# Rotary-embedding product placement, next-head operand splitting, and the RMS statistics of the differential attention heads

A Trainium2 kernel in Tile, reviewed for correctness before it was run.

## The reference

~~~python
import math
import jax
import jax.numpy as jnp
from jax import lax
import numpy as np
D_MODEL = 1024
BATCH = 1
SEQ = 512
DEPTH = 2
HEAD_DIM = 64
BLOCK_Q = 128
ROPE_THETA = 10000.0
LN_EPS = 1e-5
N_SB_HEADS = D_MODEL // (2 * HEAD_DIM)
N_DSA_HEADS = D_MODEL // (2 * HEAD_DIM)
N_IDX_HEADS = 4
IDX_DIM = 64
DSA_TOPK_MAX = 256
N_DIFF_HEADS = D_MODEL // (2 * HEAD_DIM)
DIFF_DIM = HEAD_DIM
D_FF = ((-(-8 * D_MODEL // 3)) + 255) // 256 * 256
SB_W = N_SB_HEADS * HEAD_DIM
DSA_W = N_DSA_HEADS * HEAD_DIM
EVEN_SPLITS = (SB_W, SB_W, SB_W, DSA_W, HEAD_DIM, HEAD_DIM, N_IDX_HEADS * IDX_DIM, IDX_DIM, N_IDX_HEADS)
EVEN_IN = sum(EVEN_SPLITS)
EVEN_OUT = SB_W + DSA_W
DIFF_W = N_DIFF_HEADS * 2 * DIFF_DIM
N_EVEN = (DEPTH + 1) // 2
N_ODD = DEPTH // 2
ALPHA = (2 * DEPTH) ** 0.25
BETA = (8 * DEPTH) ** -0.25
kernel_name = 'hybrid_sb_dsa_diff_block'
F32 = jnp.float32
def layer_norm(x, g, b):
    x32 = x.astype(F32)
    mu = jnp.mean(x32, axis=-1, keepdims=True)
    var = jnp.mean(jnp.square(x32 - mu), axis=-1, keepdims=True)
    return ((x32 - mu) * lax.rsqrt(var + LN_EPS) * g.astype(F32) + b.astype(F32)).astype(x.dtype)
def rms_norm(x, g):
    x32 = x.astype(F32)
    ms = jnp.mean(jnp.square(x32), axis=-1, keepdims=True)
    return (x32 * lax.rsqrt(ms + LN_EPS) * g.astype(F32)).astype(x.dtype)
def rope_tables(positions, dim):
    inv = ROPE_THETA ** (-jnp.arange(0, dim, 2, dtype=F32) / dim)
    ang = positions.astype(F32)[..., None] * inv
    return jnp.cos(ang)[:, :, None, :], jnp.sin(ang)[:, :, None, :]
def apply_rope(t, cos, sin):
    t32 = t.astype(F32)
    half = t.shape[-1] // 2
    t1, t2 = t32[..., :half], t32[..., half:]
    return jnp.concatenate([t1 * cos - t2 * sin, t2 * cos + t1 * sin], axis=-1).astype(t.dtype)
def to_blocks(t):
    b, s = t.shape[:2]
    return t.reshape((b, s // BLOCK_Q, BLOCK_Q) + t.shape[2:]).swapaxes(0, 1)
def from_blocks(o):
    nb, b, bq = o.shape[:3]
    return o.swapaxes(0, 1).reshape((b, nb * bq) + o.shape[3:])
def stick_breaking_attention(q, k, v):
    s_len, d = q.shape[1], q.shape[-1]
    scale = d ** -0.5
    key_pos = jnp.arange(s_len)
    def block(args):
        qb, start = args
        z = jnp.einsum('bqhd,bshd->bhqs', qb, k, preferred_element_type=F32) * scale
        qpos = start + jnp.arange(BLOCK_Q)
        past = key_pos[None, :] < qpos[:, None]
        log_keep = jnp.where(past, jax.nn.log_sigmoid(-z), 0.0)
        suffix = lax.cumsum(log_keep, axis=3, reverse=True) - log_keep
        w = jnp.where(past, jnp.exp(jax.nn.log_sigmoid(z) + suffix), 0.0)
        return jnp.einsum('bhqs,bshd->bqhd', w.astype(v.dtype), v)
    starts = jnp.arange(s_len // BLOCK_Q) * BLOCK_Q
    return from_blocks(lax.map(block, (to_blocks(q), starts)))
def dsa_attention(q, k, v, q_idx, k_idx, w_idx):
    s_len, d = q.shape[1], q.shape[-1]
    topk = min(DSA_TOPK_MAX, s_len // 4)
    key_pos = jnp.arange(s_len)
    gather = jax.vmap(lambda t, i: t[i])
    def block(args):
        qb, qib, wb, start = args
        qpos = start + jnp.arange(BLOCK_Q)
        causal = key_pos[None, :] <= qpos[:, None]
        logits = jnp.einsum('bqhe,bse->bhqs', qib, k_idx, preferred_element_type=F32) * IDX_DIM ** -0.5
        score = jnp.einsum('bhqs,bqh->bqs', jax.nn.relu(logits), wb.astype(F32))
        score = jnp.where(causal[None], score, -jnp.inf)
        _, sel = lax.top_k(score, topk)
        valid = sel <= qpos[None, :, None]
        kg = gather(k, sel)
        vg = gather(v, sel)
        s = jnp.einsum('bqhd,bqkd->bhqk', qb, kg, preferred_element_type=F32) * d ** -0.5
        s = jnp.where(valid[:, None], s, -jnp.inf)
        p = jax.nn.softmax(s, axis=-1)
        return jnp.einsum('bhqk,bqkd->bqhd', p.astype(vg.dtype), vg)
    starts = jnp.arange(s_len // BLOCK_Q) * BLOCK_Q
    return from_blocks(lax.map(block, (to_blocks(q), to_blocks(q_idx), to_blocks(w_idx), starts)))
def diff_attention(q, k, v, lam):
    s_len, d = q.shape[1], q.shape[-1]
    key_pos = jnp.arange(s_len)
    def block(args):
        qb, start = args
        qpos = start + jnp.arange(BLOCK_Q)
        causal = key_pos[None, :] <= qpos[:, None]
        s = jnp.einsum('bqhcd,bshcd->bhcqs', qb, k, preferred_element_type=F32) * d ** -0.5
        p = jax.nn.softmax(jnp.where(causal, s, -jnp.inf), axis=-1)
        a = p[:, :, 0] - lam * p[:, :, 1]
        return jnp.einsum('bhqs,bshe->bqhe', a.astype(v.dtype), v)
    starts = jnp.arange(s_len // BLOCK_Q) * BLOCK_Q
    return from_blocks(lax.map(block, (to_blocks(q), starts)))
def even_mixer(h, cos, sin, w_in, w_out):
    b, s, _ = h.shape
    idx, acc = [], 0
    for width in EVEN_SPLITS[:-1]:
        acc += width
        idx.append(acc)
    q_sb, k_sb, v_sb, q_dsa, k_dsa, v_dsa, q_ix, k_ix, w_ix = jnp.split(h @ w_in, idx, axis=-1)
    o_sb = stick_breaking_attention(q_sb.reshape(b, s, N_SB_HEADS, HEAD_DIM),
                                    k_sb.reshape(b, s, N_SB_HEADS, HEAD_DIM),
                                    v_sb.reshape(b, s, N_SB_HEADS, HEAD_DIM))
    o_dsa = dsa_attention(apply_rope(q_dsa.reshape(b, s, N_DSA_HEADS, HEAD_DIM), cos, sin),
                          apply_rope(k_dsa[:, :, None], cos, sin)[:, :, 0],
                          v_dsa,
                          apply_rope(q_ix.reshape(b, s, N_IDX_HEADS, IDX_DIM), cos, sin),
                          apply_rope(k_ix[:, :, None], cos, sin)[:, :, 0],
                          w_ix * N_IDX_HEADS ** -0.5)
    o = jnp.concatenate([o_sb.reshape(b, s, SB_W), o_dsa.reshape(b, s, DSA_W)], axis=-1)
    return o @ w_out
def odd_mixer(h, cos, sin, w_in, lam_q1, lam_k1, lam_q2, lam_k2, subln_g, w_out, lambda_init):
    b, s, _ = h.shape
    q, k, v = jnp.split(h @ w_in, 3, axis=-1)
    q = apply_rope(q.reshape(b, s, 2 * N_DIFF_HEADS, DIFF_DIM), cos, sin).reshape(b, s, N_DIFF_HEADS, 2, DIFF_DIM)
    k = apply_rope(k.reshape(b, s, 2 * N_DIFF_HEADS, DIFF_DIM), cos, sin).reshape(b, s, N_DIFF_HEADS, 2, DIFF_DIM)
    v = v.reshape(b, s, N_DIFF_HEADS, 2 * DIFF_DIM)
    lam = (jnp.exp(jnp.sum(lam_q1.astype(F32) * lam_k1.astype(F32)))
           - jnp.exp(jnp.sum(lam_q2.astype(F32) * lam_k2.astype(F32))) + lambda_init)
    o = diff_attention(q, k, v, lam)
    o = rms_norm(o, subln_g) * (1.0 - lambda_init)
    return o.reshape(b, s, DIFF_W) @ w_out
def swiglu(h, w_gate, w_up, w_down):
    return (jax.nn.silu(h @ w_gate) * (h @ w_up)) @ w_down
def setup_inputs(seed: int = 0) -> dict:
    key = jax.random.key(seed)
    ks = jax.random.split(key, 24)
    def nrm(i, shape, scale):
        return jax.random.normal(ks[i], shape, F32) * scale
    return {
        'x': nrm(0, (BATCH, SEQ, D_MODEL), 1.0),
        'c': nrm(1, (BATCH, D_MODEL), 1.0),
        'positions': jnp.broadcast_to(jnp.arange(SEQ, dtype=jnp.int32), (BATCH, SEQ)),
        'w_mod': nrm(2, (DEPTH, D_MODEL, 6 * D_MODEL), 0.1 * D_MODEL ** -0.5),
        'b_mod': nrm(3, (DEPTH, 6 * D_MODEL), 0.01),
        'w_in_even': nrm(4, (N_EVEN, D_MODEL, EVEN_IN), D_MODEL ** -0.5),
        'w_out_even': nrm(5, (N_EVEN, EVEN_OUT, D_MODEL), BETA * EVEN_OUT ** -0.5),
        'w_in_odd': nrm(6, (N_ODD, D_MODEL, 3 * DIFF_W), D_MODEL ** -0.5),
        'lam_q1': nrm(7, (N_ODD, DIFF_DIM), 0.1),
        'lam_k1': nrm(8, (N_ODD, DIFF_DIM), 0.1),
        'lam_q2': nrm(9, (N_ODD, DIFF_DIM), 0.1),
        'lam_k2': nrm(10, (N_ODD, DIFF_DIM), 0.1),
        'subln_g': 1.0 + nrm(11, (N_ODD, 2 * DIFF_DIM), 0.02),
        'w_out_odd': nrm(12, (N_ODD, DIFF_W, D_MODEL), BETA * DIFF_W ** -0.5),
        'ln_mix_g': 1.0 + nrm(13, (DEPTH, D_MODEL), 0.02),
        'ln_mix_b': nrm(14, (DEPTH, D_MODEL), 0.02),
        'w_gate': nrm(15, (DEPTH, D_MODEL, D_FF), D_MODEL ** -0.5),
        'w_up': nrm(16, (DEPTH, D_MODEL, D_FF), D_MODEL ** -0.5),
        'w_down': nrm(17, (DEPTH, D_FF, D_MODEL), BETA * D_FF ** -0.5),
        'ln_ffn_g': 1.0 + nrm(18, (DEPTH, D_MODEL), 0.02),
        'ln_ffn_b': nrm(19, (DEPTH, D_MODEL), 0.02),
    }
def reference(x, c, positions, w_mod, b_mod, w_in_even, w_out_even, w_in_odd, lam_q1, lam_k1,
              lam_q2, lam_k2, subln_g, w_out_odd, ln_mix_g, ln_mix_b, w_gate, w_up, w_down,
              ln_ffn_g, ln_ffn_b):
    cos, sin = rope_tables(positions, HEAD_DIM)
    mod = jnp.einsum('bd,ldm->lbm', jax.nn.silu(c), w_mod) + b_mod[:, None, :]
    for i in range(DEPTH):
        sh_m, sc_m, g_m, sh_f, sc_f, g_f = [t[:, None, :] for t in jnp.split(mod[i], 6, axis=-1)]
        h = x * (1.0 + sc_m) + sh_m
        if i % 2 == 0:
            y = even_mixer(h, cos, sin, w_in_even[i // 2], w_out_even[i // 2])
        else:
            j = i // 2
            lambda_init = 0.8 - 0.6 * math.exp(-0.3 * i)
            y = odd_mixer(h, cos, sin, w_in_odd[j], lam_q1[j], lam_k1[j], lam_q2[j], lam_k2[j],
                          subln_g[j], w_out_odd[j], lambda_init)
        x = layer_norm(ALPHA * x + (1.0 + g_m) * y, ln_mix_g[i], ln_mix_b[i])
        h = x * (1.0 + sc_f) + sh_f
        y = swiglu(h, w_gate[i], w_up[i], w_down[i])
        x = layer_norm(ALPHA * x + (1.0 + g_f) * y, ln_ffn_g[i], ln_ffn_b[i])
    return x
_drawn_inputs = setup_inputs
def setup_inputs(seed=0):
    import zlib
    import numpy as np
    out = dict(_drawn_inputs(seed))
    spreads = {}
    factors = {'b_mod': 3.051,
     'lam_q1': 33.536,
     'lam_k1': 52.408,
     'lam_q2': 26.441,
     'lam_k2': 41.327,
     'subln_g': 23.43}
    for name, (base, spread) in spreads.items():
        noise = np.random.default_rng([zlib.crc32(name.encode()), seed]).standard_normal(out[name].shape)
        drawn = base * np.exp(spread * noise) if base else spread * noise
        out[name] = jnp.asarray(drawn.astype(out[name].dtype))
    for name, factor in factors.items():
        out[name] = (out[name] * factor).astype(out[name].dtype)
    return out
~~~

## The kernel before

This version passed the check below.

Parts that the change does not touch are left out, as marked.

~~~python
import math
from contextlib import ExitStack, nullcontext
import concourse.bass as bass
import concourse.tile as tile
from concourse import mybir
from concourse._compat import with_exitstack
F32 = mybir.dt.float32
F32R = mybir.dt.float32r
I32 = mybir.dt.int32
AF = mybir.ActivationFunctionType
OP = mybir.AluOpType
AX = mybir.AxisListType
PSUM = bass.MemoryType.PSUM
P = 128
S = 512
D = 1024
KT = D // P
EPS = 1e-5
ALPHA = 4.0 ** 0.25
NEG = -1e30
TAKEN = -3e38
LAMBDA_INIT = 0.8 - 0.6 * math.exp(-0.3)
TURN_AT = 6
SB_FILL = 1.0
DSA_FILL = 0.65
DIFF_FILL = 1.3
# ... lines 27 to 33 left out
SEGS = [(0, 6), (6, 6), (12, 6), (18, 4)]
HALF = [slice(0, S), slice(S, 2 * S)]
HALVES = [(0, 256), (256, 256)]
TWO_PI_A = 6.28125
TWO_PI_B = 0.0019350051879882812
TWO_PI_C = 3.019916050561733e-07
ROUND = 12582912.0
@with_exitstack
def hybrid_kernel(ctx, tc, x, c, positions, w_mod, b_mod, w_in_even, w_out_even, w_in_odd,
                  lam_q1, lam_k1, lam_q2, lam_k2, subln_g, w_out_odd, ln_mix_g, ln_mix_b,
                  w_gate, w_up, w_down, ln_ffn_g, ln_ffn_b, cst, out):
    nc = tc.nc
    pe, act, dve, pool, sp = nc.tensor, nc.scalar, nc.vector, nc.gpsimd, nc.sync
    cp = ctx.enter_context(tc.tile_pool(name="cp", bufs=1))
    sb = ctx.enter_context(tc.tile_pool(name="sb", bufs=1))
    ps = ctx.enter_context(tc.tile_pool(name="ps", bufs=1, space=PSUM))
    def T(tag, shape, dt, bufs, name=None):
        return sb.tile(shape, dt, tag=tag, name=name or tag, bufs=bufs)
    def acc(name="pp"):
        return ps.tile([P, S], F32, tag="pp", name=name, bufs=2)
    def bank(name="z"):
        return ps.tile([P, S], F32, tag="z", name=name, bufs=6)
    def wd(name, dt=F32):
        return T("wd", [P, S], dt, 5, name)
    def ab(name, dt=F32, n=1280):
        return T("ab", [P, 1280], dt, 5, name)[:, :n]
# ... lines 60 to 63 left out
    ct = cp.tile([P, P + 2], F32, name="ct")
    crow = cp.tile([KT, P], F32, name="crow")
# ... lines 66 to 68 left out
    inv_col, sign_col = ct[:, P:P + 1], ct[:, P + 1:P + 2]
    pos_i = wd("pos_i", I32)
    sp.dma_start(pos_i, bass.AP(tensor=positions.tensor, offset=positions.offset, ap=[[0, P], [1, S]]))
    vr1 = wd("vr1")
    sp.dma_start(vr1[:96, :P], b_mod.rearrange("l (k p) -> (l k) p", p=P))
    xa = [cp.tile([P, D], F32, name=f"xa{b}") for b in range(4)]
    vr2 = T("wm", [P, S], F32, 3, "vr2")
    for i, v in enumerate((ln_mix_g, ln_mix_b, ln_ffn_g, ln_ffn_b)):
        pool.dma_start(vr2[16 * i:16 * i + 16, :P], v.rearrange("l (k p) -> (l k) p", p=P))
    pool.dma_start(vr2[64:65, :P], subln_g)
    ct2 = T("wm", [P, S], F32, 3, "ct2")
    cst_r = cp.tile([P, 4, P], F32R, name="cst_r")
    ident_r, negtri_r, negones_r, bias_sb_r = (cst_r[:, i, :] for i in range(4))
    bias_c = cp.tile([P, S], F32, name="bias_c")
    ones_m = cp.tile([P, 32], F32, name="ones_m")
    dve.memset(ones_m, 1.0)
    mhalf = cp.tile([P, 32], F32, name="mhalf")
    dve.memset(mhalf, -0.5)
    cols1 = cp.tile([P, 96], F32, name="cols1")
    cols2 = cp.tile([P, 65], F32, name="cols2")
    sc_bc = cp.tile([P, KT, 32], F32, name="sc_bc")
    silu_c = cp.tile([P, KT], F32, name="silu_c")
# ... lines 91 to 105 left out
    modc = cp.tile([P, 2, 48], F32, name="modc")
    def mod_cols(pm, n, dst, bias):
        s = wd("mods")[:, :n]
        dve.transpose(s, pm)
        dve.tensor_add(dst, s.rearrange("p (m e) -> p m e", e=32)[:, :, 0], bias)
    def quads(t):
        return t.rearrange("k (m q p) -> k q m p", q=4, p=32)
    der = cp.tile([P, 18, KT], F32, name="der")
# ... lines 114 to 122 left out
    def mod_start(m, ts):
        pm = bank("pm")[:, :64]
        for k in range(KT):
            v = ts[k // 4][:, :, k % 4, :]
            for q in range(4):
                pe.matmul(pm[32 * q:32 * q + 32, :].rearrange("a (j p) -> a j p", j=2), lhsT=sc_bc[:, k, :],
                          rhs=v[:, :, 32 * q:32 * q + 32], start=(k == 0), stop=(k == KT - 1), skip_group_check=True)
        s = wd("mods")[:, :64]
        dve.transpose(s, pm)
        pair = lambda t: t.rearrange("p (j m) -> p j m", j=2)[:, :, m]
# ... lines 133 to 139 left out
    def h_start(m, px):
        t = r1("xt")
        s1, s2 = der[:, 12, m:m + 1], modc[:, 0, m:m + 1]
        act.activation(hh[m], px, AF.Identity, scale=s1, bias=s2)
        dve.tensor_scalar(t, px, s1, s2, op0=OP.mult, op1=OP.add)
        norm_done["h"] = dve.tensor_tensor(hl[m], t, hh[m], op=OP.subtract).ins
# ... lines 146 to 151 left out
    def mod_side(l, i, wide=False):
# ... lines 153 to 162 left out
        for h in range(2):
            a = T("wm", [P, S], F32, 3, "macc")
            for k0 in range(0, KT, n):
                while todo and len(ahead) < (2 if wide else 1):
                    ahead.append(load(*todo.pop(0), n))
                t = ahead.pop(0)
# ... lines 169 to 178 left out
            if i in (2, 5):
                r = rows[l, i][:, S * h:S * h + S]
                ah, al = (T("wm", [P, S], F32R, 3, n) if wide else wd(n, F32R) for n in ("mh", "ml"))
                act.activation(ah, a, AF.Copy)
                dve.tensor_tensor(al, a, ah, op=OP.subtract)
                pe.matmul(pm, lhsT=negones_r, rhs=ah, start=True, stop=False)
                pe.matmul(pm, lhsT=negones_r, rhs=al, start=False, stop=True)
                if not wide:
                    t = wd("pmc")
                    act.activation(t, pm, AF.Copy)
                    pm = t
                dve.scalar_tensor_tensor(r, r, 1.0, pm, op0=OP.add, op1=OP.subtract)
            else:
# ... lines 192 to 195 left out
                if not wide:
                    t = wd("pmc")
                    act.activation(t[:, :P], pm[:, :P], AF.Copy)
                    pm = t
# ... lines 200 to 269 left out
    ALL = slice(0, S)
# ... lines 271 to 279 left out
    def dense(tiles, ahead=False):
        later, tiles = None, iter(tiles)
        def fetch():
            t = next(tiles, None)
            return t and (split_w(t[0]), t[1], t[0].shape[-1])
        now = fetch()
        while now:
            ((wh, wl), use, n), then = now, None
            o = acc("po")
            for k in range(KT):
                mm3(o[:n], (wh[:, k, :], wl[:, k, :]), hk(k, ALL), k == 0, k == KT - 1)
                if k == 2 and later:
                    later()
                    later = None
                if k == 3 and ahead:
                    then = fetch()
                yield 0.65
            later = use(o)
            now = then if ahead else fetch()
        if later:
            later()
            yield 0.0
    turn_b = [None]
    def turn_last():
        if turn_b[0]:
            turn_b[0]()
            turn_b[0] = None
    def dense_first(tiles, halves, before=None, split=None):
        if split is None:
            split = split_k
        group = [(split(src), use, (acc if i < 1 else bank)("pf"), src.shape[-1]) for i, (src, use) in enumerate(tiles)]
        for c0, cn in halves:
            cs = slice(c0, c0 + cn)
            for k in range(KT):
                if k == TURN_AT:
                    turn_last()
                if before:
                    before(k)
                for w, use, o, n in group:
                    mm3(o[:n, cs], w[k], hk(k, cs), k == 0, k == KT - 1)
                yield 0.65 * len(group) * cn / S
        for _, use, o, n in group:
            later = use(o)
            if later:
                later()
    def proj_tokens(w, c0, evac, parts=((0, 1, 2, 3),), split=None):
        ws = []
        for kk in range(0, KT, 4):
            t = raw().rearrange("p (k m) -> p k m", m=S)
            sp.dma_start(t, w[P * kk:P * kk + 4 * P, c0:c0 + S].rearrange("(k p) m -> p k m", p=P))
            for k2 in range(0, 4, 2):
                ws += (split or split_k)(t[:, k2:k2 + 2, :])
        for part in parts:
            os = [bank("pv") for _ in part]
            for k in range(KT):
                if k == TURN_AT:
                    turn_last()
                for b, o in zip(part, os):
                    bs = slice(P * b, P * b + P)
                    mm3(o, hk(k, bs), ws[k], k == 0, k == KT - 1)
                yield 0.65 * len(part)
            for b, o in zip(part, os):
                evac(b, o)
    cos_t = cp.tile([P, S], F32, name="cos_t")
    sin_t = cp.tile([P, S], F32, name="sin_t")
    def rope_tables():
        ang, n = wd("ang"), wd("n")
        dve.tensor_copy(ang, pos_i)
        dve.tensor_scalar(ang, ang, inv_col, None, op0=OP.mult)
        yield
        for t, turn, add in ((sin_t, 0.0, 0.0), (cos_t, 0.25, math.pi / 2)):
            dve.tensor_scalar(n, ang, 1.0 / (2 * math.pi), turn, op0=OP.mult, op1=OP.add)
            dve.tensor_scalar(n, n, ROUND, None, op0=OP.add)
            yield
            dve.tensor_scalar(n, n, -ROUND, None, op0=OP.add)
            dve.scalar_tensor_tensor(t, n, -TWO_PI_A, ang, op0=OP.mult, op1=OP.add)
            yield
            dve.scalar_tensor_tensor(t, n, -TWO_PI_B, t, op0=OP.mult, op1=OP.add)
            yield
            dve.scalar_tensor_tensor(t, n, -TWO_PI_C, t, op0=OP.mult, op1=OP.add)
            yield
            if add:
                dve.tensor_scalar(t, t, add, None, op0=OP.add)
            dve.tensor_scalar(t, t, 3.1415925, -3.1415925, op0=OP.min, op1=OP.max)
            yield
    def rope_sines():
        for t in (sin_t, cos_t):
            last = act.activation(t, t, AF.Sin)
        dve.tensor_scalar(sin_t, sin_t, sign_col, None, op0=OP.mult)
        with tc.issue_after(last.ins):
            act.preload_act_table_set("natural_log_exp_and_others")
    def rope(dst, scale):
        def use(o):
            q = wd("rq")
            act.activation(q, o, AF.Copy, scale=scale)
            t = wd("rt")
            for p0 in range(0, P, 32):
                sp.dma_start(t[p0:p0 + 32, :], q[p0 ^ 32:(p0 ^ 32) + 32, :])
            dve.tensor_tensor(t, t, sin_t, op=OP.mult)
            pool.tensor_tensor(q, q, cos_t, op=OP.mult)
            dve.tensor_tensor(dst, q, t, op=OP.add)
            made.add(id(dst))
        return use
    def keep(dst, scale=1.0):
        def use(o):
            act.activation(dst, o, AF.Copy, scale=scale)
            made.add(id(dst))
        return use
    def partial(o, b, cs, grow, first):
        if grow is None:
            dve.tensor_tensor(xa[b][:, cs], xa[b][:, cs], o, op=OP.add)
            return
        t = wd("yt")[:, :cs.stop - cs.start]
        dve.tensor_tensor(t, o, grow[:, cs], op=OP.mult)
        if first:
            dve.scalar_tensor_tensor(xa[b][:, cs], xa[b][:, cs], ALPHA, t, op0=OP.mult, op1=OP.add)
        else:
            dve.tensor_tensor(xa[b][:, cs], xa[b][:, cs], t, op=OP.add)
    def ln_cols(i, g, b, sc, sh):
        G, B = der[:, 2 * i, :], der[:, 2 * i + 1, :]
        dve.scalar_tensor_tensor(G, sc, 1.0, g, op0=OP.add, op1=OP.mult)
        dve.scalar_tensor_tensor(B, sc, 1.0, b, op0=OP.add, op1=OP.mult)
        dve.tensor_tensor(B, B, sh, op=OP.add)
        return G, B
    def ln_rows(b):
        st = T("bst", [P, 2, 6], F32, 4)
        for h in range(2):
            dve.bn_stats(st[:, h, :], xa[b][:, HALF[h]])
        v = T("lnv", [P, 4], F32, 4)
        dve.bn_aggr(v[:, 0:2], st)
        norm_done["eps"] = dve.tensor_scalar(v[:, 1:2], v[:, 1:2], EPS, None, op0=OP.add).ins
        y = v[:, 2:3]
        norm_done["pow"] = pool.tensor_tensor(y, v[:, 1:2], mhalf[:, 0:1], op=OP.pow).ins
        return v[:, 0:1], y
    def ln_block(b):
        mu, r = ln_rows(b)
        norm_done["dve"] = dve.tensor_scalar(xa[b], xa[b], mu, r, op0=OP.subtract, op1=OP.mult).ins
    def turn(bs, cols, g, bb):
        G, B = cols
        n = P * len(bs)
        cs = slice(P * bs[0], P * bs[0] + n)
        if bs[0] == 0:
            new_h()
        per = S // n
        for m0 in range(0, KT, per):
            t = bank("tx")
            for m in range(m0, m0 + per):
                for j, b in enumerate(bs):
                    pe.transpose(t[:, n * (m - m0) + P * j:n * (m - m0) + P * j + P], xa[b][:, P * m:P * m + P], ident)
            for m in range(m0, m0 + per):
                tm = t[:, n * (m - m0):n * (m - m0) + n]
                act.activation(hh[m][:, cs], tm, AF.Identity, scale=G[:, m:m + 1], bias=B[:, m:m + 1])
                h = wd("hf")[:, :n]
                act.activation(h, tm, AF.Identity, scale=G[:, m:m + 1], bias=B[:, m:m + 1])
                last = (pool if m % 2 else dve).tensor_tensor(hl[m][:, cs], h, hh[m][:, cs], op=OP.subtract)
        norm_done["pool"] = last.ins
        if bs[-1] == 3:
            scaled.append((g, bb))
    scaled = []
    def residual():
        g, b = scaled.pop()
        g, b = row_of(g, "lng", ab("lng", n=D)), row_of(b, "lnb", ab("lnb", n=D))
        with after_norm("pool"):
            for blk in range(4):
                pool.tensor_tensor(xa[blk], xa[blk], g, op=OP.mult)
                pool.tensor_tensor(xa[blk], xa[blk], b, op=OP.add)
    def norm_to_h(cols, g, b):
        def after(blk, stage):
            if stage == 0:
                ln_block(blk)
            elif blk == 2:
                turn((0, 1), cols, g, b)
            elif blk == 3:
                turn_b[0] = lambda: turn((2, 3), cols, g, b)
        return after
    def rows_w(w, k0, nk, h):
        t = raw()[:, :nk * S].rearrange("p (k m) -> p k m", m=S)
        sp.dma_start(t, w[P * k0:P * k0 + P * nk, S * h:S * h + S].rearrange("(k p) m -> p k m", p=P))
        return t
    def down(w, k0, ops, grow, first):
        nk = len(ops)
        for h in range(2):
            os = [bank("pd") for _ in range(4)]
            for kk in range(0, nk, 2):
                if kk % 4 == 0:
                    t = rows_w(w, k0 + kk, min(4, nk - kk), h)
                wh, wl = split_w(t[:, kk % 4:kk % 4 + 2, :])
                for j in range(2):
                    for b in range(4):
                        bs = slice(P * b, P * b + P)
                        oh, ol = ops[kk + j]
                        mm3(os[b], (oh[:, bs], ol[:, bs]), (wh[:, j, :], wl[:, j, :]), kk + j == 0, kk + j == nk - 1)
                        yield 0.65
            for b in range(4):
                partial(os[b], b, HALF[h], grow, first)
    def down_beside(w, k0, ops, grow, first):
# ... lines 476 to 485 left out
    def down_lead(w, k0, ops, lead=4, gate=None):
        ws, os = {}, {}
        for h in range(2):
            t = rows_w(w, k0, 4, h)
            for kk in range(0, 4, 2):
                tt = t[:, kk:kk + 2, :]
                if gate is not None:
                    pool.tensor_tensor(tt, tt, gate[:, HALF[h]].unsqueeze(1).to_broadcast([P, 2, S]), op=OP.mult)
                wh, wl = split_w(tt)
                for j in range(2):
# ... lines 496 to 518 left out
    def ffn(l, grow, after):
        pend = None
        for si, (f0, nf) in enumerate(SEGS):
# ... lines 522 to 534 left out
            for f2 in range(f0, f0 + nf, 2):
# ... lines 536 to 538 left out
                for j in range(2):
                    js = slice(P * j, P * j + P)
                    g = wd("sg")
                    tiles += [(tg[:, :, js], gate_use(g)), (tu[:, :, js], up_use(g))]
                if si == 0 and f2 == 0:
                    yield from dense_first(tiles, HALVES, None, split_first)
                else:
                    yield from dense(tiles)
                if si == 0 and f2 == f0 + 2:
                    residual()
            if pend:
# ... lines 550 to 552 left out
    W = w_in_even[0]
# ... lines 554 to 556 left out
    vd = cp.tile([P, 4, 64], F32, name="vd")
    wix = cp.tile([P, 4, 4], F32, name="wix")
# ... lines 559 to 566 left out
    for k0, k1 in ((0, 2), (2, 4), (4, 8)):
        for b in range(4):
            sp.dma_start(xa[b][:, P * k0:P * k1], x[0, P * b:P * b + P, P * k0:P * k1])
        for v, c0 in first_w:
            sp.dma_start(v[:, k0:k1, :], W[P * k0:P * k1, c0:c0 + v.shape[2]].rearrange("(k p) m -> p k m", p=P))
        for m in range(k0 + 1, min(k1 + 1, KT)):
            mts[m] = mod_load(m)
            if m == 5:
                sp.dma_start(ct2, cst[:, P + 2:5 * P + 2])
    beside_k = {}
    def key_and(dst, n, name):
        def use(o):
            a = beside_k[name] = ab(name, n=S)
            act.activation(a[:64 + n, :], o[:64 + n, :], AF.Copy)
            t = wd("rt")
            for p0 in (0, 32):
                sp.dma_start(t[p0:p0 + 32, :], a[p0 ^ 32:(p0 ^ 32) + 32, :])
            dve.tensor_tensor(t[:64, :], t[:64, :], sin_t[:64, :], op=OP.mult)
            q = wd("rq")
            pool.tensor_tensor(q[:64, :], a[:64, :], cos_t[:64, :], op=OP.mult)
            dve.tensor_tensor(dst[:64, :], q[:64, :], t[:64, :], op=OP.add)
            sp.dma_start(dst[64:, :], dst[:64, :])
            made.add(id(dst))
        return use
    def first_products():
# ... lines 592 to 611 left out
        for k in range(KT):
# ... lines 613 to 621 left out
            for i, (src, use, ws, o, n) in enumerate(group):
                if i == 0 and k < KT - 1:
                    mod_start(k + 1, mts[k + 1])
                    h_start(k + 1, h_turn(k + 1))
# ... lines 626 to 636 left out
    def index_scores():
# ... lines 638 to 644 left out
        for i in range(3, 0, -1):
# ... lines 646 to 650 left out
            for hd in range(4):
                pb = 64 * (hd % 2)
                o = bank("ix")[:, :n]
                pe.matmul(o, lhsT=qix[hd // 2][pb:pb + 64, P * i:P * i + P], rhs=kix[pb:pb + 64, :n], start=True, stop=True)
                t = wd("ixr")[:, :n]
                act.activation(t, o, AF.Relu)
                dve.scalar_tensor_tensor(sc, t, wix[:, i, hd:hd + 1], sc, op0=OP.mult, op1=OP.add)
                if hd % 2:
                    yield
    def top_keys():
        for i in range(3, 0, -1):
            sc = scores[i]
            for r in range(16):
                top = T("top8", [P, 8], F32, 2)
                dve.max(out=top, in_=sc)
                dve.match_replace(out=sc, in_to_replace=top, in_values=sc, imm_value=TAKEN)
                yield
# ... lines 668 to 675 left out
    def put_o(hp, o):
        a, b = r1("o_h", F32R), r1("o_l", F32R)
        if hp < 7:
            t = wd("ot")
            act.activation(t, o, AF.Copy)
            act.activation(a, t, AF.Copy)
            pool.tensor_tensor(b, t, a, op=OP.subtract)
        else:
            act.activation(a, o, AF.Copy)
            dve.tensor_tensor(b, o, a, op=OP.subtract)
        oT[hp] = (a, b)
    STRIP = ((0, 0, 0, 512), (1, 0, 512, 384), (2, 0, 1024, 256), (1, 384, 896, 128))
    SPAN = ((0, 0, 512), (1, 512, 1024), (2, 1024, 1280))
    def sb_heads(qk):
        Z, WT = {}, {}
        def scores_of(h):
# ... lines 692 to 700 left out
            for i, a, b in SPAN:
                zi, e, l = z[i][:, :b - a], slice(a, b), wd("l")[:, :b - a]
                act.activation(l, zi, AF.Abs)
                act.activation(l, l, AF.Exp, scale=-1.0)
                act.activation(l, l, AF.Ln, bias=1.0)
                dve.scalar_tensor_tensor(l, zi, 0.0, l, op0=OP.max, op1=OP.add)
                dve.tensor_copy(hi[:, e], l)
                pool.tensor_tensor(lo[:, e], l, hi[:, e], op=OP.subtract)
            WT[h] = hi, lo
            return 4.3 if h > 5 else 2.3
# ... lines 711 to 744 left out
    def masked(e, nm, z, m):
        dve.tensor_tensor_reduce(out=e, in0=z, in1=m, scale=-1.0, scalar=3e38, op0=OP.add, op1=OP.min, accum_out=nm)
    def both_scores(zs, q, k, cs, n):
        terms = ((0, 0), (0, 1), (1, 0))
# ... lines 749 to 752 left out
    def transposed(e, i, eng):
        n = P * (i + 1)
        t = bank("tp")
        for s in range(i + 1):
            turned[0] = pe.transpose(t[:, P * s:P * s + P], e[:, P * s:P * s + P], ident).ins
        a = wd("pt")
        if eng is act:
            act.activation(a[:, :n], t[:, :n], AF.Copy)
# ... lines 761 to 763 left out
    def pipeline(units, stages, tail):
        st = [{} for _ in units]
        last = max(lag for _, lag in stages)
        for t in range(len(units) + last):
            for f, lag in stages:
# ... lines 769 to 773 left out
    def dsa_heads(qd, kd):
        O, Q, K = {}, {}, []
# ... lines 776 to 784 left out
        def one(u, st):
            hp, i = u
            if hp == 0 and i == 0:
                halves_of(0)
            if i == 2 and hp < 3:
                halves_of(hp + 1)
            n = P * (i + 1)
# ... lines 792 to 796 left out
            for j, z in enumerate(zs):
                nm = T("nm", [P, 1], F32, 8)
                masked(es[j], nm, z, maskb[i])
                act.activation(es[j], es[j], AF.Exp, scale=-1.0, bias=nm, accum_out=ss[:, j:j + 1])
            dve.reciprocal(rr, ss)
            for j in range(2):
# ... lines 803 to 818 left out
                put_o(4 + hp, o)
            return 0.3 * (i + 1)
        yield from pipeline([(hp, i) for hp in range(4) for i in range(4)], ((one, 0), (two, L1), (three, L1 + 1)), TAIL1)
    qk_sb += [(r1("q_sb"), r1("k_sb")) for _ in range(3)]
    def even_rest():
        def qk_tiles():
            for hp in range(1, 4):
                if hp < 3:
                    t = [load_cols(W, c0 + P * hp, P * hp) for c0 in (0, 512)]
                js = slice(P * (hp == 3), P * (hp == 3) + P)
                yield t[0][:, :, js], keep(qk_sb[hp][0], 0.125)
                yield t[1][:, :, js], keep(qk_sb[hp][1])
        yield from dense(chain(qk_tiles(), col_tiles(W, 1536, [rope(q, 0.125) for q in qd])), True)
    def late(n, g):
        for _ in range(n):
            yield
        yield from g
    topk = late(2, chain(index_scores(), top_keys()))
    drain(beside(proj_tokens(W, 1024, evac_v), topk, 1))
    rest = beside(even_rest(), topk, 1)
    got_rows = []
    def mods_even():
        yield from mod_side(0, 2)
        got_rows.append(0)
        yield from mod_side(0, 3)
        yield from mod_side(0, 4)
    mods0 = mods_even()
    rest = beside(rest, mods0, 4)
    weave(beside(sb_heads(qk_sb), mods0, 1), rest, SB_FILL)
    for _ in topk:
        pass
    def even_fill(rest):
        yield from rest
        while not got_rows:
            next(mods0)
        yield from beside(down_beside(w_out_even[0], 0, oT[:4], rows[0, 2], True), mods0, 2)
        drain(mods0)
    rest = even_fill(rest)
    weave(dsa_heads(qd, kd), rest, DSA_FILL)
    drain(rest)
    cols = ln_cols(0, cols2[:, 0:8], cols2[:, 16:24], mcol(0, 4), mcol(0, 3))
    drain(down_last(w_out_even[0], 4, oT[4:], rows[0, 2], norm_to_h(cols, ln_mix_g[0], ln_mix_b[0]), LEAD1))
    cols1c = []
    def mods_ffn0():
        yield from mod_side(0, 5, True)
        yield from mod_side(1, 0, True)
        yield from mod_side(1, 1, True)
        yield from mod_side(1, 3, True)
        yield from mod_side(1, 4, True)
        yield from mod_side(1, 2, True)
    mods = mods_ffn0()
    def after_ffn0(blk, stage):
        if not cols1c:
            drain(mods)
            cols1c.append(norm_to_h(ln_cols(1, cols2[:, 32:40], cols2[:, 48:56], mcol(1, 1), mcol(1, 0)), ln_ffn_g[0], ln_ffn_b[0]))
        cols1c[0](blk, stage)
    drain(beside(ffn(0, lambda: rows[0, 5], after_ffn0), late(10, mods), 4))
    W = w_in_odd[0]
    lam = cp.tile([P, 8], F32, name="lam")
    lam_in = wd("lam_in")[:, :256].rearrange("p (a b) -> p a b", b=64)
    for i, v in enumerate((lam_q1, lam_k1, lam_q2, lam_k2)):
        sp.dma_start(lam_in[:, i, :], bass.AP(tensor=v.tensor, offset=v.offset, ap=[[0, P], [1, 64]]))
    for i in range(2):
        pr = wd("lam_p")[:, :64]
        dve.tensor_tensor(pr, lam_in[:, 2 * i, :], lam_in[:, 2 * i + 1, :], op=OP.mult)
        dve.tensor_reduce(lam[:, i:i + 1], pr, axis=AX.X, op=OP.add)
        act.activation(lam[:, 2 + i:3 + i], lam[:, i:i + 1], AF.Exp)
    dve.tensor_tensor(lam[:, 4:5], lam[:, 2:3], lam[:, 3:4], op=OP.subtract)
    dve.tensor_scalar(lam[:, 5:6], lam[:, 4:5], LAMBDA_INIT, None, op0=OP.add)
    dve.tensor_scalar(lam[:, 6:7], lam[:, 5:6], -1.0, None, op0=OP.mult)
    lam_n = lam[:, 6:7]
    sub_g = cp.tile([P, 1], F32, name="sub_g")
    dve.tensor_scalar(sub_g, cols2[:, 64:65], 1.0 - LAMBDA_INIT, None, op0=OP.mult)
    v_od = {}
    def evac_vo(h2):
        def evac(b, o):
            v_od[b, h2] = r1("v_od")
            act.activation(v_od[b, h2], o, AF.Copy)
        return evac
    drain(proj_tokens(W, 2048, evac_vo(0), ((0, 1), (2, 3)), split_first))
    drain(proj_tokens(W, 2048 + S, evac_vo(1)))
    def diff_heads(qk):
        O, Q, SS = {}, {}, {}
        def parts_of(h):
            need(*qk[h])
            Q[h] = []
            for tag, x in zip(("wh", "wl"), qk[h]):
                t = T(tag, [P, 1024], F32R, 4)
                act.activation(t[:, :S], x, AF.Copy)
                pool.tensor_tensor(t[:, S:], x, t[:, :S], op=OP.subtract)
                Q[h].append((t[:, :S], t[:, S:]))
        def one(u, st):
            h, i = u
            if h == 0 and i == 0:
                parts_of(0)
            if i == 2 and h < 7:
                parts_of(h + 1)
            n = P * (i + 1)
            e = ab("e", n=1024)
            es = [e[:, S * j:S * j + n] for j in range(2)]
            if i == 0:
                SS[h] = T("ss", [P, 2, 4], F32, 8)
            ss, cc = SS[h], T("rr", [P, 2], F32, 8)
            zs = [bank("zq")[:, :n] for _ in range(2)]
            both_scores(zs, *Q[h], slice(P * i, P * i + P), n)
            for j, z in enumerate(zs):
                nm = T("nm", [P, 1], F32, 8)
                masked(es[j], nm, z, bias_c[:, S - n:])
                if j == 0:
                    dve.tensor_scalar(nm, nm, -9.0 * math.log(2.0), None, op0=OP.add)
                act.activation(es[j], es[j], AF.Exp, scale=-1.0, bias=nm, accum_out=ss[:, j, i:i + 1])
            dve.reciprocal(cc[:, 0:1], ss[:, 1, i:i + 1])
            dve.tensor_scalar(cc[:, 1:2], cc[:, 0:1], ss[:, 0, i:i + 1], lam_n, op0=OP.mult, op1=OP.mult)
            dve.scalar_tensor_tensor(es[0], es[1], cc[:, 1:2], es[0], op0=OP.mult, op1=OP.add)
            st["e"] = es[0]
            return 0.3 * (i + 1) + 0.1
        def two(u, st):
            h, i = u
            st["t"] = transposed(st["e"], i, act)
            return 0.11 * (i + 1)
        def three(u, st):
            h, i = u
            if h not in O:
                O[h] = bank("o_df")
            o = O[h]
            for s in range(i + 1):
                pe.matmul(o[:, P * i:P * i + P], lhsT=st["t"][:, P * s:P * s + P], rhs=v_od[s, h // 4][:, P * (h % 4):P * (h % 4) + P],
                          start=(s == 0), stop=(s == i), skip_group_check=True)
            if i == 3:
                oc = wd("oc")
                dve.tensor_scalar(oc, o, 2.0 ** 64, -2.0 ** 64, op0=OP.min, op1=OP.max)
                sq = wd("sq")
                act.activation(sq, oc, AF.Square, scale=1.0 / 16)
                r = T("st", [P, 5, 4], F32, 2)
                s0 = SS[h][:, 0, :]
                dve.tensor_reduce(r[:, 0, :], sq.rearrange("p (i e) -> p i e", e=P), axis=AX.X, op=OP.add)
                dve.tensor_tensor(r[:, 4, :], s0, s0, op=OP.mult)
                dve.scalar_tensor_tensor(r[:, 1, :], r[:, 4, :], 2.0 ** 120, r[:, 0, :], op0=OP.mult, op1=OP.is_gt)
                dve.tensor_scalar(r[:, 2, :], r[:, 0, :], 2.0 ** 121, 2.0, op0=OP.min, op1=OP.mult)
                dve.scalar_tensor_tensor(r[:, 2, :], r[:, 4, :], EPS, r[:, 2, :], op0=OP.mult, op1=OP.add)
                pool.tensor_tensor(r[:, 3, :], r[:, 2, :], mhalf[:, :4], op=OP.pow)
                dve.tensor_tensor(r[:, 3, :], r[:, 3, :], r[:, 1, :], op=OP.mult)
                on = st["on"] = wd("on")
                norm_done["mix"] = dve.tensor_tensor(on.rearrange("p (i e) -> p i e", e=P), o.rearrange("p (i e) -> p i e", e=P),
                                  r[:, 3, :].unsqueeze(2).to_broadcast([P, 4, P]), op=OP.mult).ins
            return 0.22 * (i + 1)
        def four(u, st):
            h, i = u
            if i < 3:
                return 0.0
            po = bank("po")
            for j in range(4):
                pe.transpose(po[:, P * j:P * j + P], st["on"][:, P * j:P * j + P], ident)
            of = wd("of")
            act.activation(of, po, AF.Copy, scale=sub_g)
            a, b = r1("o_h", F32R), r1("o_l", F32R)
            act.activation(a, of, AF.Copy)
            pool.tensor_tensor(b, of, a, op=OP.subtract)
            oT[h] = (a, b)
            return 0.43
        yield from pipeline([(h, i) for h in range(8) for i in range(4)], ((one, 0), (two, L2), (three, L2 + 1), (four, L2 + 3)), TAIL2)
    qk_od = [(r1("q_od"), r1("k_od")) for _ in range(8)]
    def odd_rest(h0, h1, t=[None]):
        for h in range(h0, h1):
            if h % 2 == 0:
                t[0] = load_cols(W, P * h, 256), load_cols(W, D + P * h, 256)
            js = slice(P * (h % 2), P * (h % 2) + P)
            yield t[0][0][:, :, js], rope(qk_od[h][0], 0.125)
            yield t[0][1][:, :, js], rope(qk_od[h][1], 1.0)
    oT = [None] * 8
    residual()
    rest = dense(odd_rest(0, 8), True)
    for _ in range(2 * ODD0 * KT):
        next(rest)
    def odd_fill():
        yield from rest
        while oT[3] is None:
            yield None
        yield from down_beside(w_out_odd[0], 0, oT[:4], rows[1, 2], True)
    rest2 = odd_fill()
    low_on(dve, dve, pool)
    weave(diff_heads(qk_od), rest2, DIFF_FILL)
    drain(rest2)
    cols = ln_cols(2, cols2[:, 8:16], cols2[:, 24:32], mcol(1, 4), mcol(1, 3))
    drain(down_last(w_out_odd[0], 4, oT[4:], rows[1, 2], norm_to_h(cols, ln_mix_g[1], ln_mix_b[1]), LEAD2))
    low_on(dve)
    stat = {}
    def moved(b, r, cs):
        nm = T("lnm", [P, 1], F32, 4)
        dve.scalar_tensor_tensor(nm, stat[b][0], -1.0, r, op0=OP.mult, op1=OP.mult)
        t = xa[b][:, cs]
        act.activation(t, t, AF.Identity, scale=r, bias=nm)
        pool.tensor_tensor(t, t, rows["g"][:, cs], op=OP.mult)
        pool.tensor_tensor(t, t, rows["b"][:, cs], op=OP.add)
    def away(e, b, cs):
        e.dma_start(out[0, P * b:P * b + P, cs], xa[b][:, cs])
    def last_norm(b):
        mu, r = stat[b]
        if b < 3:
            moved(b, r, HALF[1])
        for cs in HALF if b == 3 else HALF[:1]:
            t = xa[b][:, cs]
            dve.scalar_tensor_tensor(t, t, mu, rows["g"][:, cs], op0=OP.subtract, op1=OP.mult)
        for q, cs in ((sp, slice(0, 384)), (act, slice(384, 768)), (sp, slice(768, D))) if b == 3 else ((sp, HALF[0]),):
            t = xa[b][:, cs]
            dve.scalar_tensor_tensor(t, t, r, rows["b"][:, cs], op0=OP.mult, op1=OP.add)
            away(q, b, cs)
        if b < 3:
            away(act, b, HALF[1])
    def finish(b, stage):
        if stage:
            return
        if b == 0:
            rows["g"], rows["b"] = row_of(ln_ffn_g[1], "lng"), row_of(ln_ffn_b[1], "lnb", ab("lnb", n=D))
        stat[b] = ln_rows(b)
        last_norm(b)
    drain(beside(ffn(1, lambda: rows[1, 5], finish), late(8, mod_side(1, 5, True)), 4))
_INS = ['x', 'c', 'positions', 'w_mod', 'b_mod', 'w_in_even', 'w_out_even', 'w_in_odd', 'lam_q1', 'lam_k1',
        'lam_q2', 'lam_k2', 'subln_g', 'w_out_odd', 'ln_mix_g', 'ln_mix_b', 'w_gate', 'w_up', 'w_down',
        'ln_ffn_g', 'ln_ffn_b']
def shape_constants():
    import numpy as np
    a = np.zeros((P, 5 * P + 2), np.float32)
    i = np.arange(P)
    a[:, 0:P] = np.eye(P)
    o = P + 2
    a[:, o:o + P] = -(i[:, None] >= i[None, :]).astype(np.float32)
    a[:, o + P:o + 2 * P] = -1.0
# ... lines 1047 to 1050 left out
    a[:, P] = np.tile(inv, 4)
# ... lines 1052 to 1055 left out
def kernel(**inputs):
# ... lines 1057 to 1061 left out
    for name in _INS:
        a = _np.ascontiguousarray(inputs[name])
        arrays[f"in_{name}_dram"] = a
        args.append(nc.dram_tensor(f"in_{name}_dram", a.shape, mybir.dt.from_np(a.dtype), kind="ExternalInput").ap())
    a = shape_constants()
    arrays["in_cst_dram"] = a
    args.append(nc.dram_tensor("in_cst_dram", a.shape, F32, kind="ExternalInput").ap())
    args.append(nc.dram_tensor("out_0_dram", (1, S, D), F32, kind="ExternalOutput").ap())
# ... lines 1070 to 1074 left out
~~~

## The change

The change shortens the vector and scratch work around the odd layer's differential attention. The rotary helper writes the cosine product straight into its destination and adds the sine part in place, so the scratch copy `q` is released sooner. The next head's query and key are split into high and low parts one unit earlier, giving the tensor engine more lead. The squared norm is taken directly from the PSUM accumulator, which saves one full-width vector pass and one scratch tile per head.

~~~diff
--- before.py
+++ after.py
@@ -375,10 +375,10 @@
             t = wd("rt")
             for p0 in range(0, P, 32):
                 sp.dma_start(t[p0:p0 + 32, :], q[p0 ^ 32:(p0 ^ 32) + 32, :])
             dve.tensor_tensor(t, t, sin_t, op=OP.mult)
-            pool.tensor_tensor(q, q, cos_t, op=OP.mult)
-            dve.tensor_tensor(dst, q, t, op=OP.add)
+            pool.tensor_tensor(dst, q, cos_t, op=OP.mult)
+            dve.tensor_tensor(dst, dst, t, op=OP.add)
             made.add(id(dst))
         return use
     def keep(dst, scale=1.0):
         def use(o):
@@ -910,9 +910,9 @@
         def one(u, st):
             h, i = u
             if h == 0 and i == 0:
                 parts_of(0)
-            if i == 2 and h < 7:
+            if i == 1 and h < 7:
                 parts_of(h + 1)
             n = P * (i + 1)
             e = ab("e", n=1024)
             es = [e[:, S * j:S * j + n] for j in range(2)]
@@ -944,12 +944,10 @@
             for s in range(i + 1):
                 pe.matmul(o[:, P * i:P * i + P], lhsT=st["t"][:, P * s:P * s + P], rhs=v_od[s, h // 4][:, P * (h % 4):P * (h % 4) + P],
                           start=(s == 0), stop=(s == i), skip_group_check=True)
             if i == 3:
-                oc = wd("oc")
-                dve.tensor_scalar(oc, o, 2.0 ** 64, -2.0 ** 64, op0=OP.min, op1=OP.max)
                 sq = wd("sq")
-                act.activation(sq, oc, AF.Square, scale=1.0 / 16)
+                act.activation(sq, o, AF.Square, scale=1.0 / 16)
                 r = T("st", [P, 5, 4], F32, 2)
                 s0 = SS[h][:, 0, :]
                 dve.tensor_reduce(r[:, 0, :], sq.rearrange("p (i e) -> p i e", e=P), axis=AX.X, op=OP.add)
                 dve.tensor_tensor(r[:, 4, :], s0, s0, op=OP.mult)
~~~

## The check

The check is the build for the chip, then a run in the instruction-level simulator with its race detector on. The run must end, and the outputs must be finite and agree with the reference within bounds. The ways it can end:

A. it passes
B. a data race: two accesses to the same memory (SBUF, PSUM or DRAM) that nothing orders, a PSUM bank conflict among them
C. a semaphore race: a wait that different increments can meet, or an increment or clear that is not ordered with a wait and can change what the wait sees
D. deadlock or hang: instructions wait on each other for ever, whether the build finds the cycle, the simulator stops, or the run times out
E. NaN or inf turns up in an output or on the way
F. wrong values: finite, but they differ from the reference by more than the check allows
G. a read of memory that was never written or still holds another tile's data, or an access out of bounds
H. the build refuses the kernel: no space, an operand or instruction that the hardware rules do not allow, or a check of the builder such as low-precision accumulation
I. the chip stops the program with an error

## The review, before the run

**Square without the clamp (least trusted).** Before, `oc` held `o` within ±2^64. The square of `oc/16` was then at most 2^120, and a sum of 128 of them at most 2^127. Now `act.activation(sq, o, AF.Square, scale=1.0 / 16)` overflows once |o| passes 2^68. The row sum overflows once the rms of `o` passes about 2^64.5.

This range cannot be dismissed. The factors multiply the two lambda dot products by about 1758 and 1093, so their spreads are about 140 and 87 before the exponential. A finite reference still permits lambda close to the fp32 limit. Here `o` is `ss0` times the reference row, with `ss0` between 2^-9 and 1. Overflow therefore needs lambda somewhere around 2^70 or more.

If the sum becomes inf, the downstream arithmetic holds:
- `is_gt` against `s0² * 2^120` is false, giving 0.
- `min` with 2^121 and the multiply by 2 give 2^122, and the power is about 2^-61.
- That is multiplied by 0, and `on = o * 0` is 0 for finite `o`.

The old clamp gave the same zero. With `s0 <= 1`, any element at the clamp already made the comparison false. Below the clamp both versions are identical. The numerical result does not change; the open question is an inf in `sq` or `r[:, 0, :]` that the simulator might refuse on the way.

**PSUM bank of `o`.** ScalarE now reads the bank for `sq`, and VectorE reads it later for `on`. The Trainium skill's "PSUM — Partial Sum Buffer" says even two reads from different engines collide in one bank and quadrant. They are ordered here: `on` needs `r[:, 3, :]`, which needs `r[:, 0, :]`, which needs `sq`. The PE writes precede both by data dependency, and the bank is released only after `on`. All four column blocks are written by `i == 3`.

**Rotary helper.** `dst` is now written by GpSimd and then read and rewritten by VectorE. Both accesses are tracked on one tile, with identical full-tile patterns for the in-place add. All operands are in SBUF. `q_od` and `k_od` come from `r1` without a dtype. `r1("xt")` is used the same way as a full-precision temporary, so no extra F32R rounding is expected. The rounded results and their order of addition are the same. `dst` still takes its slot between the same neighbours of its tag, and `made.add(id(dst))` still follows the last write.

**Earlier `parts_of(h + 1)`.** `need(*qk[h])` still drives the projections until both tiles are made, so nothing is read unwritten. Tags `wh` and `wl` have 4 slots. At `(h, 1)`, `Q[h-1]` has had its last read at `(h-1, 3)`. Live tiles per tag are `Q[h]`, `Q[h+1]`, and the `now` and `then` weights of `dense(..., True)`, which makes 4. That peak existed before at `(h, 2)`; only its duration grows. The next `fetch` at `k == 3` comes after the previous weights' last product. `down_beside` already overlapped two held heads. It starts only once `oT[3]` exists, after heads 0 to 3; any later `need` targets projections `rest` has already finished.

**Scratch tag `wd`, 5 slots.** Live at worst are `on`, two `pt`, and two short-lived tiles. Removing `oc` lowers the pressure, and `q` is freed after the GpSimd product. No new cycle appears.

**`r1` pressure.** Once `rope` has made them, query and key tiles are read only by `parts_of`, so reading them earlier releases them earlier.

**Semaphores and build rules.** No hand-written waits are touched. GpSimd touches no PSUM, and an activation may read PSUM into SBUF. No low-precision accumulation is introduced.

The remaining doubt is whether the tested lambda is large enough to overflow, and whether an intermediate inf is refused. The retained `min` and `is_gt` cover the arithmetic, so passing is more likely.

Chances: A 61%, B 2%, C 1%, D 5%, E 25%, F 3%, G 1%, H 2%, I 0%.
Forecast: A

## The result

The version produced NaN or inf.

~~~text
NonfiniteError: dt.float32@o_df_6931_set:[[512, 128], [1, 512]]_acted has 13839 nonfinite elements, 21.11663818359375%
~~~

## The repair

A later version passed the same check. Against the failing version:

~~~diff
--- before.py
+++ after.py
@@ -940,25 +940,25 @@
             h, i = u
             if h not in O:
                 O[h] = bank("o_df")
             o = O[h]
             for s in range(i + 1):
                 pe.matmul(o[:, P * i:P * i + P], lhsT=st["t"][:, P * s:P * s + P], rhs=v_od[s, h // 4][:, P * (h % 4):P * (h % 4) + P],
                           start=(s == 0), stop=(s == i), skip_group_check=True)
             if i == 3:
                 sq = wd("sq")
-                act.activation(sq, o, AF.Square, scale=1.0 / 16)
+                act.activation(sq, o, AF.Square, scale=2.0 ** -32)
                 r = T("st", [P, 5, 4], F32, 2)
                 s0 = SS[h][:, 0, :]
                 dve.tensor_reduce(r[:, 0, :], sq.rearrange("p (i e) -> p i e", e=P), axis=AX.X, op=OP.add)
                 dve.tensor_tensor(r[:, 4, :], s0, s0, op=OP.mult)
-                dve.scalar_tensor_tensor(r[:, 1, :], r[:, 4, :], 2.0 ** 120, r[:, 0, :], op0=OP.mult, op1=OP.is_gt)
-                dve.tensor_scalar(r[:, 2, :], r[:, 0, :], 2.0 ** 121, 2.0, op0=OP.min, op1=OP.mult)
+                dve.scalar_tensor_tensor(r[:, 1, :], r[:, 4, :], 2.0 ** 64, r[:, 0, :], op0=OP.mult, op1=OP.is_gt)
+                dve.tensor_scalar(r[:, 2, :], r[:, 0, :], 2.0 ** 65, 2.0 ** 57, op0=OP.min, op1=OP.mult)
                 dve.scalar_tensor_tensor(r[:, 2, :], r[:, 4, :], EPS, r[:, 2, :], op0=OP.mult, op1=OP.add)
                 pool.tensor_tensor(r[:, 3, :], r[:, 2, :], mhalf[:, :4], op=OP.pow)
                 dve.tensor_tensor(r[:, 3, :], r[:, 3, :], r[:, 1, :], op=OP.mult)
                 on = st["on"] = wd("on")
                 norm_done["mix"] = dve.tensor_tensor(on.rearrange("p (i e) -> p i e", e=P), o.rearrange("p (i e) -> p i e", e=P),
                                   r[:, 3, :].unsqueeze(2).to_broadcast([P, 4, P]), op=OP.mult).ins
             return 0.22 * (i + 1)
         def four(u, st):
             h, i = u
~~~

## Which parts matter

Each of these was run through the same check:

- only the part of the repair at lines 949 to 949 (from `act.activation(sq, o, AF.Square, scale=1.0 / 16)`) of the failing version: gave wrong values ("output 0 (1, 512, 1024): relative error 1.412e+00 (under 2e-2 is asked for); farthest at (0, 224, 555): 3.6510021686553955 for -3.602813243865967")
- only the part of the repair at lines 954 to 955 (from `dve.scalar_tensor_tensor(r[:, 1, :], r[:, 4, :], 2.0 ** 120, r[:, 0, :`) of the failing version: produced NaN or inf, as before

## Why

**The fault.** The change removes the clamp `dve.tensor_scalar(oc, o, 2.0 ** 64, -2.0 ** 64, op0=OP.min, op1=OP.max)` and squares the accumulator directly with `act.activation(sq, o, AF.Square, scale=1.0 / 16)`. With the clamp, the square was at most (2^64/16)^2 = 2^120. Without it, the square passes the fp32 limit of about 2^128 once |o| reaches about 2^68.

In this data `o` does reach that size. `o` is the first softmax numerator minus lambda times a rescaled second one, applied to the values. Lambda is a difference of two exponentials, each of a dot product of widely scaled vectors, plus a constant.

**The message.** It names an activation of `o_df`, and in the printed code the only activation that reads that bank is the Square. Its pattern is 128 by 512, which is 65536 elements, and 13839 of them is the printed 21.1 percent. `o` itself was finite: the version before computed the same `o`, multiplied it in `on`, and passed. The nonfinite values are therefore squares of finite numbers. The tool objects at `sq`, ahead of the reduction and the guards.

**What the guards did.** For such a row the sum would be inf, the `is_gt` false, the `min` 2^121 and the final factor 0. The reference also overflows there: its sum of squares is inf, its `rsqrt` gives 0 and the row is 0. The arithmetic suggests that the result would have been right (not run), but a value on the way was not finite.

**The repair.** The lines belong together.
- `scale=2.0 ** -32` makes the square o² · 2^-64, which stays finite up to |o| of about 2^96.
- The gate 2^64 against sum · 2^-64 is the same test as 2^120 against sum / 2^8: both ask for sum < s0² · 2^128.
- The cap 2^65 times 2^57 gives 2^122, as 2^121 times 2 did. Below the cap, 2^-64 · 2^57 gives sum / 128, the mean, as before.

The runs of parts confirm this. The new constants alone leave the Square as it was, and it overflows as before. The new scale alone removes the inf but gives wrong values: the mean is sum · 2^-63 instead of sum · 2^-7, too small by 2^56, and the gate stays open up to s0² · 2^184, so rows that should be zero are kept.

Very small `o` is not harmed. Squares underflow below |o| of about 2^-31, which takes less than 2^-62 from the mean. The epsilon term is at least about 2^-35, since `s0` is at least 2^-9.

**Cure or silence.** It keeps the intermediates finite and the formula unchanged, over a wider range. It does not restore the clamp's protection: an element beyond 2^96, or a row whose rms passes about 2^92.5, would overflow again (not run).

**Unrelated.** The rotary lines and the earlier `parts_of(h + 1)` stay in the repaired version, which passes.

**Not settled.** The runs do not show which head overflowed, how large `o` becomes, or how the error of the scale-only run divides between wrong mean and open gate.

## On a chip

Nothing shown ran on a chip. If Square returned +inf there, the code's `is_gt`, `min` and multiplication by 0 would still give zero rows, so the output would probably be unharmed. The Trainium skill's "ScalarE activation tables: per-element evaluation and per-set limits" says that finite inputs at or above a function's high threshold use its high saturation cubic, and it does not give Square's table, so what Square returns there is not settled.

## The review in hindsight

The review put the fault first, called it least trusted, worked out the 2^68 limit correctly and gave E 25 percent. It then chose A with "The retained `min` and `is_gt` cover the arithmetic, so passing is more likely." That answers whether the output is right. The case also covers an inf on the way, so the covering lines could not help: they run after `sq` is written.

Two things in the code spoke for E. The `min` at 2^121 and the `is_gt` already turn an infinite sum into zero, as the review itself showed, so the removed clamp had no numerical effect on the result. What it did was keep `sq` and its sum finite. And the clamp, the gate at 2^120 and the cap at 2^121 matter only for rows of enormous size, which suggests that such rows occur. The review noted lambda's wide spread but left "whether the tested lambda is large enough to overflow" as an open doubt instead of weighing these guards as evidence.

Its findings that the rotary lines, the earlier splitting and the order of reads on the bank of `o` were safe agree with the repaired run.

## What to carry to other kernels

When a clamp before a square or an exponential is removed, work out the largest input at which the next result is still finite, and check every intermediate tile, not only the output. Later guards such as a `min` or a comparison that gives zero cannot save a check that looks at an activation's result before they run, as here. If a scale is changed to gain range, change every threshold and factor that carries its square in the same edit: here either half alone failed.
